# A change to a kernel

A Trainium2 kernel in Tile. Each change is traced through the code before it is run; then its result is given, and at the end why.

## The inputs

From the reference program:

~~~python
D_MODEL = 1024
BATCH = 1
SEQ = 256
DEPTH = 1
N_MIXERS = 4
NORM_EPS = 1e-6
GLA_HEADS = 4
GLA_DK = D_MODEL // 2
GLA_DV = D_MODEL
GLA_RANK = 16
GLA_TAU = 16.0
GLA_CHUNK = 64
GLA_IN = 2 * GLA_DK + 2 * GLA_DV + GLA_RANK
RWKV_HEAD = 64
RWKV_HEADS = D_MODEL // RWKV_HEAD
RWKV_DECAY_RANK = 64
RWKV_A_RANK = 64
RWKV_GATE_RANK = 128
RWKV_GN_EPS = 64e-5
RWKV_SHIFT_MIXES = 6
SB_HEADS = 16
SB_HEAD_DIM = D_MODEL // SB_HEADS
SB_BLOCK = 128
ML_HEADS = 4
ML_DK = D_MODEL // 2
ML_DV = D_MODEL
ML_CHUNK = 64
ML_IN = 2 * ML_DK + 2 * ML_DV + 2 * ML_HEADS
FFN_DIM = 2816
CONV_WIDTH = 3
ATT_HEADS = 8
ATT_HEAD_DIM = 128
KV_LATENT = 256
IDX_HEADS = 8
IDX_DIM = 64
TOPK_MAX = 256
Q_BLOCK = 128
ATT_SCALE = ATT_HEAD_DIM ** -0.5
INDEX_SCALE = (IDX_HEADS ** -0.5) * (IDX_DIM ** -0.5)
DN_HEADS = 8
DN_DK = 128
DN_DV = 128
CONV_WIDTH_2 = 4
CHUNK = 64
N_GROUPS = 4
EXPERTS_PER_GROUP = 8
N_EXPERTS = N_GROUPS * EXPERTS_PER_GROUP
EXPERT_TOPK = 2
EXPERT_FF = 512
MOE_BLOCK = 128
def setup_inputs(seed=0):
    out = dict(first_inputs(seed))
    for name, value in second_inputs(seed + 1).items():
        if name != "x":
            out[name + "_2"] = value
    return out
def setup_inputs(seed=0):
    import zlib
    import numpy as np
    out = dict(_drawn_inputs(seed))
    spreads = {}
    factors = {'l0_gla_out_norm': 2.958,
     'l0_norm2': 2.858,
     'l0_ffn_conv_b': 2.822,
     'b_ada_2': 3.515,
     'kv_norm_g_2': 7.494,
     'dn_norm_g_2': 31.643}
    for name, (base, spread) in spreads.items():
        noise = np.random.default_rng([zlib.crc32(name.encode()), seed]).standard_normal(out[name].shape)
        drawn = base * np.exp(spread * noise) if base else spread * noise
        out[name] = jnp.asarray(drawn.astype(out[name].dtype))
    for name, factor in factors.items():
        out[name] = (out[name] * factor).astype(out[name].dtype)
    return out
~~~

## The kernel

This version passes the check below. Parts that the changes do not touch are left out, as marked.

~~~python
import itertools
from contextlib import ExitStack
import numpy as np
import concourse.bass as bass
import concourse.tile as tile
from concourse import mybir
F32 = mybir.dt.float32
F32R = mybir.dt.float32r
I32 = mybir.dt.int32
AF = mybir.ActivationFunctionType
ALU = mybir.AluOpType
AX = mybir.AxisListType.X
PSUM = bass.MemoryType.PSUM
DRAM = bass.MemoryType.DRAM
T, D = 256, 1024
FF = 2816
NE = 32
CAP = 64
NRAW, NHI, NLO = 6, 4, 4
N_WO, N_UP, DN_ADA = 5, 4, range(18)
BIG = 1e30
ALPHA = float(2.0 ** 0.25)
ATT_SCALE = 128.0 ** -0.5
IDX_SCALE = (8.0 ** -0.5) * (64.0 ** -0.5)
C_COLS = {}
# ... lines 26 to 28 left out
    same = (s // 64) == (t // 64)
# ... lines 30 to 44 left out
    for tb in range(2):
# ... lines 46 to 56 left out
CONST = constants()
N_KEEP = C_COLS["u16"][0]
V_SIZES = [("gcw", 66), ("ucw", 66), ("gcb", 22), ("ucb", 22), ("cvw", 96), ("c", 8), ("bada", 48), ("fn", 8), ("lg", 8),
           ("lb", 8)]
V_COLS = {}
# ... lines 62 to 65 left out
V_N = _o
R_NAMES = ["norm1", "out_norm", "norm2", "ln_g1", "ln_b1"]
R_N = len(R_NAMES) * 1024
S_SIZES = [("kvg", 256), ("dng", 128), ("alog", 8), ("dtb", 8)]
S_COLS = {}
# ... lines 71 to 74 left out
S_N = _o
def build(tc, I, out, dbg=None):
    nc = tc.nc
    with ExitStack() as ctx:
        _build(ctx, tc, nc, I, out, dbg or {})
def _build(ctx, tc, nc, I, out, dbg):
    pe, act, dve, pool = nc.tensor, nc.scalar, nc.vector, nc.gpsimd
    keep = ctx.enter_context(tc.tile_pool(name="keep", bufs=1))
    wp = ctx.enter_context(tc.tile_pool(name="wp", bufs=3))
    resp = ctx.enter_context(tc.tile_pool(name="resp", bufs=2))
    xsp = ctx.enter_context(tc.tile_pool(name="xsp", bufs=1))
    smp = ctx.enter_context(tc.tile_pool(name="smp", bufs=4))
    pm = ctx.enter_context(tc.tile_pool(name="pm", bufs=4, space=PSUM))
    ps = ctx.enter_context(tc.tile_pool(name="ps", bufs=4, space=PSUM))
    dp = ctx.enter_context(tc.tile_pool(name="dp", bufs=1, space=DRAM))
    def tap(name, ap):
        if name in dbg:
            nc.sync.dma_start(out=dbg[name], in_=ap)
    def bank(pool_=None, name="bank"):
        p = ps if pool_ is None else pool_
        return p.tile([128, 512], F32, tag="b", name=name)
    xres = resp.tile([128, 2, 1024], F32, tag="res", name="xres")
    cst = keep.tile([128, N_KEEP], F32, name="cst")
    rstk = ExitStack()
    rp = rstk.enter_context(tc.tile_pool(name="early", bufs=1, side="right", reuse_waits="tile"))
    cst2 = rp.tile([128, CONST.shape[1] - N_KEEP], F32, name="cst2")
    junks = ExitStack()
    junkp = junks.enter_context(tc.tile_pool(name="junkp", bufs=2, side="right", reuse_waits="tile"))
    adas = ExitStack()
    adap = adas.enter_context(tc.tile_pool(name="ada", bufs=1))
    gla = ExitStack()
    gp = gla.enter_context(tc.tile_pool(reuse_waits="tile", name="gla", bufs=1))
    def g4(shape, name):
        return gp.tile([128] + list(shape), F32, tag="g4", name=name, bufs=8)
# ... lines 109 to 115 left out
    mhalf = keep.tile([128, 32], F32, name="mhalf")
    pool.memset(mhalf, -0.5)
    vec = rp.tile([128, V_N], F32, name="vec")
    svec = rp.tile([128, S_N], F32, name="svec")
    def C(n):
        o, s = C_COLS[n]
        return cst[:, o:o + s] if o < N_KEEP else cst2[:, o - N_KEEP:o - N_KEEP + s]
    def V(n):
        o, s = V_COLS[n]
        return vec[:, o:o + s]
    def SV(n):
        o, s = S_COLS[n]
        return svec[:, o:o + s]
    ident = C("ident")
    def row(n, pl, eng=None, **kw):
        r = pl.tile([128, 1024], F32, name="row_" + n, **kw)
        i = R_NAMES.index(n)
        (eng or pool).dma_start(out=r, in_=I["rows"][i * 1024:(i + 1) * 1024].partition_broadcast(128))
        return r
    lo_last, hi_last, raw_last = [None], [None], [None]
    pins = []
    def wload(src, kn, cn):
        raw = wp.tile([128, kn, cn], F32, tag="raw", name="raw", bufs=NRAW)
        raw_last[0] = nc.sync.dma_start(out=raw, in_=src).ins
        lo = wp.tile([128, kn, cn], F32R, tag="lo", name="wlo", bufs=NLO)
        hi = wp.tile([128, kn, cn], F32R, tag="hi", name="whi", bufs=NHI)
        with ExitStack() as st:
            if pins:
                for i in pins.pop(0):
                    st.enter_context(tc.issue_after(i))
            hi_last[0] = act.activation(out=hi, in_=raw, func=AF.Copy).ins
            lo_last[0] = dve.tensor_tensor(out=lo, in0=raw, in1=hi.bitcast(F32), op=ALU.subtract).ins
        return hi, lo
    def kslice(w, k0, kn, c0, cn):
        return w[k0 * 128:(k0 + kn) * 128, c0:c0 + cn].rearrange("(k p) n -> p k n", p=128)
    mm_last = [None]
    def mm3(o, ah, al, bh, bl, start, stop, **kw):
        pe.matmul(o, lhsT=ah, rhs=bh, start=start, stop=False, **kw)
        pe.matmul(o, lhsT=ah, rhs=bl, start=False, stop=False, **kw)
        mm_last[0] = pe.matmul(o, lhsT=al, rhs=bh, start=False, stop=stop, **kw).ins
# ... lines 156 to 169 left out
    def linA_(xs, w, K, c0, sink, head=1, tail=1, fine=1):
        xh, xl = xs
        KT = K // 128
        for ct in range(2):
            p = [bank(pm) for _ in range(2)]
            def part(tb, k0, kn, hi, lo, cs=slice(0, 512)):
                ts = slice(tb * 128, (tb + 1) * 128)
                for k in range(kn):
                    kk = k0 + k
                    mm3(p[tb][:, cs], xh[:, kk, ts], xl[:, kk, ts], hi[:, k, cs], lo[:, k, cs], kk == 0, kk == KT - 1, skip_group_check=fine > 1)
# ... lines 180 to 199 left out
    def turns(*gens):
        gens = list(gens)
        while gens:
            for g in list(gens):
                try:
                    next(g)
                    yield
                except StopIteration:
                    gens.remove(g)
    def run(*gens):
        for _ in turns(*gens):
            pass
    def linA(*a, **k):
        run(linA_(*a, **k))
    def linB(*a, **k):
        run(linB_(*a, **k))
    def xtile(slot, dt=F32, name="xt", shape=(8, 256)):
        return xsp.tile([128] + list(shape), dt, tag=f"x{slot}", name=name)
    def split_pair(h, l):
        return xtile(h, F32R, "xh"), xtile(l, F32R, "xl")
    def tsplit_block(src, tb, xs, scale=1.0, kqs=(0, 1)):
        xh, xl = xs
        for kq in kqs:
# ... lines 223 to 234 left out
    def rsqrt(ms, eps, n):
        a = smp.tile([128, n], F32, tag="rs_a", name="rs_a")
        r = smp.tile([128, n], F32, tag="rs_r", name="rs_r")
        dve.tensor_scalar(out=a, in0=ms, scalar1=eps, scalar2=None, op0=ALU.add)
        pool.tensor_tensor(out=r, in0=a, in1=mhalf[:, :n], op=ALU.pow)
        return r
    def junk():
        return junkp.tile([128, 516], F32, tag="junk", name="junk")
    def rms_stat(src, n, scale):
        if n <= 512:
            ms = smp.tile([128, 1], F32, tag="ms", name="ms")
            act.activation(out=junk()[:, :n], in_=src, func=AF.Square, scale=scale, accum_out=ms)
            return rsqrt(ms, 1e-6, 1)
        m2 = smp.tile([128, 2], F32, tag="ms2", name="ms2")
        for i in range(2):
            half_stat(m2, i, src[:, i * 512:(i + 1) * 512])
        return half_rms(m2)
    def half_stat(m2, i, src):
        act.activation(out=junk()[:, :512], in_=src, func=AF.Square, scale=1 / 32.0, accum_out=m2[:, i:i + 1])
    def half_rms(m2):
        a = smp.tile([128, 1], F32, tag="rs_a1", name="rs_a1")
        r = smp.tile([128, 1], F32, tag="rs_r1", name="rs_r1")
        dve.scalar_tensor_tensor(out=a, in0=m2[:, 0:1], scalar=1e-6, in1=m2[:, 1:2], op0=ALU.add, op1=ALU.add)
        pow_last[0] = pool.tensor_tensor(out=r, in0=a, in1=mhalf[:, :1], op=ALU.pow).ins
        return r
    xs1 = split_pair(0, 1)
    def norm_split(src, g, tmp, tb, xs, r):
        for c in range(2):
            cs = slice(c * 512, (c + 1) * 512)
            dve.scalar_tensor_tensor(out=tmp[:, cs], in0=src[:, cs], scalar=r, in1=g[c], op0=ALU.mult, op1=ALU.mult)
        return tsplit_block(tmp, tb, xs)
    n1h = n1[:, 0:512], n1[:, 512:1024]
    va = gp.tile([128, 2, 1024], F32, name="va")
    def sink_v(ct, tb, p):
        act.activation(out=va[:, tb, ct * 512:(ct + 1) * 512], in_=p, func=AF.Copy)
    gv = linA_(xs1, I["l0_gla_w_in"], 1024, 1024, sink_v, head=2)
    r1 = rms_stat(xres[:, 0], 1024, 1 / 32.0), rms_stat(xres[:, 1], 1024, 1 / 32.0)
    for tb in range(2):
# ... lines 273 to 279 left out
    condT = adap.tile([128, 8], F32, name="condT")
    ada_acc = {}
    modT = adap.tile([128, 6, 8], F32, name="modT")
    def ada(m, kk):
        raw = wp.tile([128, 1024], F32, tag="raw", name="raw_a", bufs=NRAW)
        nc.sync.dma_start(out=raw, in_=I["w_ada_2"][0][kk * 128:(kk + 1) * 128, m * 1024:(m + 1) * 1024])
        if kk == 0:
            ada_acc[m] = adap.tile([128, 1024], F32, tag="ada", name="ada_acc")
# ... lines 288 to 310 left out
    def adas_():
        while ada_todo:
            ada(*ada_todo.pop(0))
            yield
    ada_gen = adas_()
    def ada_with(g):
        for _ in g:
            next(ada_gen, None)
            yield
    rowscr = dp.tile([9, 1024], F32, name="rowscr")
    ro = adap.tile([128, 9, 8], F32, name="ro")
    gbt = keep.tile([128, 2, 8], F32, name="gbt")
    sh1_, sc1_, gt1_, sh2_, sc2_, gt2_ = (modT[:, m] for m in range(6))
    def rows_out(n0, n):
        p = bank()
        pe.transpose(p[0:n * 8, 0:128], ro[:, n0:n0 + n].rearrange("p n j -> p (n j)"), ident)
        oT = adap.tile([n * 8, 128], F32, name=f"oT{n0}")
        dve.tensor_copy(out=oT, in_=p[0:n * 8, 0:128])
        pool.dma_start(out=rowscr[n0:n0 + n].rearrange("n (j c) -> (n j) c", j=8), in_=oT)
    def rows_a():
        dve.scalar_tensor_tensor(out=ro[:, 0], in0=sc1_, scalar=1.0, in1=V("fn"), op0=ALU.add, op1=ALU.mult)
        dve.tensor_scalar(out=ro[:, 1], in0=V("fn"), scalar1=ALPHA, scalar2=None, op0=ALU.mult)
        dve.tensor_copy(out=ro[:, 2], in_=sh1_)
        rows_out(0, 3)
    def rows_b():
        dve.tensor_scalar(out=ro[:, 3], in0=gt1_, scalar1=1.0, scalar2=None, op0=ALU.add)
        dve.tensor_scalar(out=ro[:, 4], in0=gt2_, scalar1=1.0, scalar2=None, op0=ALU.add)
        dve.scalar_tensor_tensor(out=ro[:, 5], in0=sc2_, scalar=1.0, in1=V("lg"), op0=ALU.add, op1=ALU.mult)
        dve.scalar_tensor_tensor(out=ro[:, 6], in0=sc2_, scalar=1.0, in1=V("lb"), op0=ALU.add, op1=ALU.mult)
        dve.tensor_tensor(out=ro[:, 6], in0=ro[:, 6], in1=sh2_, op=ALU.add)
        dve.tensor_scalar(out=ro[:, 7], in0=V("lg"), scalar1=ALPHA, scalar2=None, op0=ALU.mult)
        dve.tensor_scalar(out=ro[:, 8], in0=V("lb"), scalar1=ALPHA, scalar2=None, op0=ALU.mult)
        dve.tensor_copy(out=gbt, in_=ro[:, 5:7])
        rows_out(3, 6)
    def spread(src, n, ct, p=None):
        more, p = p is not None, bank() if p is None else p
        for j in range(4):
            r = n * 8 + ct * 4 + j
            pe.matmul(p[:, j * 128:(j + 1) * 128], lhsT=ident[0:src.shape[0], r:r + 1].to_broadcast([src.shape[0], 128]), rhs=src,
                      start=not more or j == 0, stop=not more, skip_group_check=more)
        return p
    def spread_to(out, src, n):
        for ct in range(2):
            act.activation(out=out[:, ct * 512:(ct + 1) * 512], in_=spread(src, n, ct), func=AF.Copy)
        return out
    def scrow(src, name, pl, **kw):
        r = pl.tile([128, 1024], F32, name=name, **kw)
        pool.dma_start(out=r, in_=src.partition_broadcast(128))
        return r
    with gla:
        w = I["l0_gla_w_in"]
        wup = gp.tile([17, 512], F32, name="wup")
# ... lines 363 to 365 left out
        al = gp.tile([32, 256], F32, name="al")
# ... lines 367 to 369 left out
        def sink_q(ct, p):
            act.activation(out=qT[:, ct * 2:ct * 2 + 2], in_=p, func=AF.Copy, scale=128.0 ** -0.5)
        def sink_k(ct, p):
            hs = slice(ct * 2, ct * 2 + 2)
            act.activation(out=kT[:, hs], in_=p, func=AF.Copy)
            for t in (en, ed):
                dve.tensor_tensor(out=t[:, hs], in0=t[:, hs], in1=kT[:, hs], op=ALU.mult)
        def sink_r(ct, tb, p):
            s = slice(ct * 512, (ct + 1) * 512)
            g = gp.tile([128, 512], F32, tag="gr", name="gr", bufs=2)
            act.activation(out=g, in_=p, func=AF.Silu)
            dve.tensor_tensor(out=og[tb][:, s], in0=og[tb][:, s], in1=g, op=ALU.mult)
            if ct == 0:
                tsplit_block(og[tb], tb, xs2, kqs=(0,))
# ... lines 384 to 390 left out
        for tb in range(2):
# ... lines 392 to 395 left out
        for tb in range(2):
# ... lines 397 to 423 left out
        for _ in range(GR):
            next(gr)
        after = mm_last[0]
        scT = g4([2, 4, 128], "scT")
        ket = g4([2, 4, 128], "ket")
        for tb in range(2):
# ... lines 430 to 442 left out
        for _ in range(GR2):
            next(gr)
        after = mm_last[0]
        S = [None] * 4
        og = []
        for tb in range(2):
            og.append(g4([1024], "og"))
            for h in range(4):
# ... lines 451 to 454 left out
                for half in range(2):
# ... lines 456 to 460 left out
                    if n < 3:
                        sp = bank()[:, 0:256]
                        pe.matmul(sp, lhsT=ket[rs, tb, h], rhs=va[rs, tb, vs], start=True, stop=True)
                        sn = gp.tile([128, 256], F32, tag=f"S{h}", name=f"S{h}", bufs=2)
# ... lines 465 to 473 left out
        for tb in range(2):
            tsplit_block(og[tb], tb, xs2, kqs=(1,))
    x1 = resp.tile([128, 2, 1024], F32, tag="res", name="x1")
    def sink_res(xin, xout, m2, more=None):
        def f(ct, tb, p):
            s = slice(ct * 512, (ct + 1) * 512)
            dve.tensor_tensor(out=xout[:, tb, s], in0=p, in1=xin[:, tb, s], op=ALU.add)
            half_stat(m2[tb], ct, xout[:, tb, s])
            if more:
                more(tb, s)
        return f
    def ms2s():
        return [smp.tile([128, 2], F32, tag="ms2", name="ms2") for _ in range(2)]
    m2x1 = ms2s()
    scr = [[dp.tile([8 * 16512], F32, name=f"scr{i}{hg}") for hg in range(2)] for i in range(2)]
    xs3 = split_pair(0, 1)
    hst = ExitStack()
    hp_ = hst.enter_context(tc.tile_pool(reuse_waits="tile", name="hrow", bufs=1))
    with tc.tile_pool(reuse_waits="tile", name="ffn", bufs=2) as fp:
        n2 = row("norm2", fp, bufs=1)
        xn2 = [fp.tile([128, 1024], F32, tag="xn", name="xn2") for _ in range(2)]
        def gained(tb, s):
            if s.start == 0:
                dve.tensor_tensor(out=xn2[tb][:, s], in0=x1[:, tb, s], in1=n2[:, s], op=ALU.mult)
# ... lines 498 to 503 left out
        for tb in range(2):
# ... lines 505 to 515 left out
        hh = fp.tile([128, 22, 256], F32R, name="hh", bufs=1)
        hl = fp.tile([128, 22, 256], F32R, name="hl", bufs=1)
# ... lines 518 to 523 left out
        def conv(p, c, ch, cw, cb, o):
            wv = V(cw).rearrange("p (j c) -> p j c", j=3)
            act.activation(out=o, in_=p[:, c], func=AF.Identity, scale=wv[:, 2, ch:ch + 1], bias=V(cb)[:, ch:ch + 1])
            dve.scalar_tensor_tensor(out=o[:, 1:], in0=p[:, c, :255], scalar=wv[:, 1, ch:ch + 1], in1=o[:, 1:],
                                     op0=ALU.mult, op1=ALU.add)
            dve.scalar_tensor_tensor(out=o[:, 2:], in0=p[:, c, :254], scalar=wv[:, 0, ch:ch + 1], in1=o[:, 2:],
                                     op0=ALU.mult, op1=ALU.add)
        for i in range(11):
            gu = {}
            def sink(nm, cw, cb):
                def f(ct, p):
                    o = fp.tile([128, 2, 256], F32, tag=nm, name=nm)
                    for c in range(2):
                        conv(p, c, i * 2 + c, cw, cb, o[:, c])
                    gu[nm] = o
                return f
# ... lines 540 to 548 left out
        xp = resp.tile([128, 2, 1024], F32, tag="res", name="xp")
        h1 = [fp.tile([128, 1024], F32, tag="xn", name=f"h1{i}") for i in range(2)]
        m2xp = ms2s()
        def scaled(tb, s):
            dve.tensor_tensor(out=h1[tb][:, s], in0=xp[:, tb, s], in1=sc1[:, s], op=ALU.mult)
# ... lines 554 to 567 left out
        for tb in range(2):
# ... lines 569 to 576 left out
    def sink_z(ct, tb, p):
        zv = ytok[tb].rearrange("p (h t) -> p h t", h=8)[:, ct * 4:ct * 4 + 4]
        act.activation(out=zv, in_=h4(p), func=AF.Silu)
        pool.tensor_tensor(out=zv, in0=zv, in1=SV("dng")[:, None, :].to_broadcast([128, 4, 128]), op=ALU.mult)
    gz = linA_(xsh, w, 1024, 4952, sink_z, head=ZH)
    for _ in range(ZH):
        next(gz)
    x2 = xp
    with tc.issue_after(lo_last[0]):
        for tb in range(2):
# ... lines 587 to 591 left out
    dst = dstk.enter_context(tc.tile_pool(reuse_waits="tile", name="second", bufs=1))
    dnk = ExitStack()
    dnp = dnk.enter_context(tc.tile_pool(reuse_waits="tile", name="dn", bufs=1))
    sbc = ExitStack()
    sb = sbc.enter_context(tc.tile_pool(reuse_waits="tile", name="idx", bufs=1))
    def q4(shape=(128, 4, 256), name="q4", bufs=1):
        return sb.tile(list(shape), F32, tag=name, name=name, bufs=bufs)
    cqk = [dst.tile([128, 8, 256], F32, tag="cq", name="cqk0")]
    ytok = [dnp.tile([128, 1024], F32, name=f"ytok{i}") for i in range(2)]
    bc4 = lambda ap: ap[:, :, None].to_broadcast([128, 4, 128])
    mg = resp.tile([128, 2, 1024], F32, tag="res", name="mg")
    g1_ = dst.tile([128, 2, 1024], F32, name="g1_")
    def sink_g(t):
        def f(ct, tb, p):
            act.activation(out=t[:, tb, ct * 512:(ct + 1) * 512], in_=p, func=AF.Tanh, scale=0.5)
        return f
    def sink_b(t, fin):
        def f(ct, tb, p):
            g = t[:, tb, ct * 512:(ct + 1) * 512]
            dve.scalar_tensor_tensor(out=g, in0=g, scalar=1.0, in1=p, op0=ALU.add, op1=ALU.mult)
            if fin:
                dve.tensor_tensor(out=g, in0=g, in1=g1_[:, tb, ct * 512:(ct + 1) * 512], op=ALU.add)
        return f
    kidx = sb.tile([128, 256], F32, name="kidx")
    smT = sb.tile([128, 256], F32, name="smT")
    def sink_sm(ct, p):
        act.activation(out=kidx[0:64], in_=p[0:64, 0], func=AF.Copy)
        act.activation(out=smT[64:96], in_=p[64:96, 0], func=AF.Copy)
    linB(xsh, I["wsm"], 0, 128, sink_sm)
    pool.dma_start(out=kidx[64:128], in_=kidx[0:64])
    smt = sb.tile([128, 2, 24], F32, name="smt")
    p = bank()
    for tb in range(2):
# ... lines 625 to 631 left out
        for tb in range(2):
# ... lines 633 to 636 left out
    for tb in range(2):
        r = rms_stat(pv[:, tb], 256, 1 / 16.0)
        dve.scalar_tensor_tensor(out=kv[:, tb], in0=pv[:, tb], scalar=r, in1=SV("kvg"), op0=ALU.mult, op1=ALU.mult)
    kvh = dst.tile([128, 2, 256], F32R, name="kvh")
    kvl = dst.tile([128, 2, 256], F32R, name="kvl")
# ... lines 642 to 644 left out
        for tb in range(2):
# ... lines 646 to 650 left out
    wi = sb.tile([128, 2, 8], F32, name="wi")
    dve.tensor_scalar(out=wi, in0=smt[:, :, 0:8], scalar1=IDX_SCALE, scalar2=None, op0=ALU.mult)
    mb = []
    for tb in range(2):
        Sk = 128 * (tb + 1)
        acc = sb.tile([128, 256], F32, tag="iacc", name="iacc", bufs=2)
        for h in range(8):
# ... lines 658 to 660 left out
            rl = sb.tile([128, 256], F32, tag="rl", name="rl", bufs=3)
# ... lines 662 to 668 left out
        v0 = sb.tile([128, 256], F32, tag="tkv", name="tkv", bufs=2)
        v1 = sb.tile([128, 256], F32, tag="tkv", name="tkw", bufs=2)
# ... lines 671 to 674 left out
        for it in range(8):
            m8 = sb.tile([128, 8], F32, tag="m8", name="m8", bufs=2)
            dve.max(out=m8, in_=v0[:, :Sk])
            dve.match_replace(out=v0[:, :Sk], in_to_replace=m8, in_values=v0[:, :Sk], imm_value=-3e38)
        m = dst.tile([128, 256], F32, tag="mb", name="mb", bufs=2)
# ... lines 680 to 682 left out
    cqk.append(xtile(0, name="cqk1"))
    cvs = xtile(1, name="cvs")
    def dn_conv(hg, *others):
        cv = {"q": cqk[hg][:, 0:4], "k": cqk[hg][:, 4:8], "v": cvs[:, hg * 4:hg * 4 + 4]}
        ssq = smp.tile([128, 2, 2, 4], F32, tag="ssq", name="ssq", bufs=2)
        convs = []
        for i, (nm, base) in enumerate((("q", 0), ("k", 8), ("v", 16))):
# ... lines 690 to 714 left out
        def allc():
            for g in convs:
                yield from g
        return cv, ssq, turns(allc(), *others)
    def s16(name, n=8):
        return dst.tile([128, 2, n], F32, name=name)
    b8 = lambda ap: ap[:, None, :].to_broadcast([128, 2, 8])
    av, bv = smt[:, :, 8:16], smt[:, :, 16:24]
    za = sb.tile([128, 2, 8], F32, name="za")
    zb = sb.tile([128, 2, 8], F32, name="zb")
# ... lines 725 to 730 left out
    ea = sb.tile([128, 8], F32, name="ea")
# ... lines 732 to 734 left out
    be = s16("be")
# ... lines 736 to 738 left out
    GG = s16("GG", 16)
    p = bank()
    pv = p[:, 0:32].rearrange("p (t c) -> p t c", t=2)
    for tb in range(2):
# ... lines 743 to 745 left out
    G, GL = GG[:, :, 0:8], GG[:, :, 8:16]
# ... lines 747 to 751 left out
    wr = sb.tile([128, 8, 36], F32, name="wr")
    pool.dma_start(out=wr, in_=I["wr"].rearrange("(k p) n -> p k n", p=128))
    wgb = [keep.tile([128, 8, 36], F32, name="wg"), sb.tile([128, 8, 36], F32, name="wb")]
    wgs = sb.tile([128, 2, 36], F32, name="wgs")
    wst = keep.tile([128, 2, 36], F32, name="wst")
# ... lines 757 to 766 left out
    sb = sbc.enter_context(tc.tile_pool(reuse_waits="tile", name="dnb", bufs=1))
    def dtile(shape, name, bufs=1):
        return sb.tile([128] + list(shape), F32, tag=name, name=name, bufs=bufs)
    def turned(src):
        p = bank()
        for h in range(4):
            pe.transpose(h4(p)[:, h], src[:, h:h + 1].to_broadcast([128, 128]), ident)
        return p
    def dn_prep_a(hg, cv, ssq):
# ... lines 776 to 778 left out
        rqk = smp.tile([128, 2, 2, 4], F32, tag="rqk", name="rqk", bufs=2)
# ... lines 780 to 784 left out
        bk = smp.tile([128, 2, 4], F32, tag="bk", name="bk", bufs=2)
        kg = smp.tile([128, 2, 4], F32, tag="kg", name="kg", bufs=2)
        kt_ = smp.tile([128, 2, 4], F32, tag="kt", name="kt", bufs=2)
# ... lines 788 to 790 left out
        AT = dtile((2, 4, 128), "AT")
        qkT = dst.tile([128, 2, 4, 128], F32, tag="qkT", name="qkT", bufs=2)
        gl = smp.tile([128, 2, 4, 2], F32, tag="gl", name="gl", bufs=2)
        for tb in range(2):
# ... lines 795 to 824 left out
        W = dtile((512,), "am", 2)[0:64, 0:256].rearrange("p (a b) -> p a b", a=16)
# ... lines 826 to 834 left out
    def dn_prep_b(hg, d, others, n):
# ... lines 836 to 838 left out
        TT = dtile((2, 4, 128), "TT")
# ... lines 840 to 842 left out
        for tb in range(2):
# ... lines 844 to 853 left out
        for _ in itertools.islice(others, n):
            pass
        nwT = kbg
        for tb in range(2):
# ... lines 858 to 862 left out
        for l in (4, 5):
# ... lines 864 to 868 left out
            for tb in range(2):
                am = dtile((4, 128), "am", 2)
                pool.tensor_tensor(out=am, in0=AT[:, tb], in1=C(f"m{l}")[:, None, :].to_broadcast([128, 4, 128]), op=ALU.mult)
                X = dtile((4, 128), "X", 2)
# ... lines 873 to 878 left out
            for tb in range(2):
                X = Xs[tb]
# ... lines 881 to 889 left out
        for tb in range(2):
# ... lines 891 to 895 left out
    def dn_chunks(hg, d):
# ... lines 897 to 899 left out
        for n in range(4):
# ... lines 901 to 921 left out
            def inter(start):
                for h in range(4):
                    pe.matmul(pov[rs, h], lhsT=qd[:, h, n * 64:(n + 1) * 64], rhs=St[:, h], start=start and h == 0, stop=False, skip_group_check=True)
# ... lines 925 to 933 left out
            if half == 1:
# ... lines 935 to 938 left out
                ms = smp.tile([128, 4], F32, tag="ms4", name="ms4", bufs=2)
                dve.tensor_reduce(out=ms, in_=jv, op=ALU.add, axis=AX)
                dve.tensor_scalar(out=ms, in0=ms, scalar1=1 / 128.0, scalar2=1e-6, op0=ALU.mult, op1=ALU.add)
                rr = smp.tile([128, 4], F32, tag="rr4", name="rr4", bufs=2)
# ... lines 943 to 952 left out
    qa = dst.tile([128, 8, 256], F32, tag="cq", name="qa")
    def sink_qa(ct, p):
        act.activation(out=qa[:, ct * 2:ct * 2 + 2], in_=p, func=AF.Copy)
    kth, vat = [], []
    def kv_():
        wuk, wuv = (I[n][0].rearrange("h (k p) d -> p (h k) d", p=128) for n in ("w_uk_2", "w_uv_2"))
        for hp in range(4):
            if hp % 2 == 0:
                hi, lo = wload(wuk[:, hp * 4:hp * 4 + 8], 8, 128)
                kth.append(dst.tile([128, 4, 256], F32, tag="qkT", name="kth", bufs=2))
# ... lines 963 to 985 left out
    def more():
        yield from linA_(xsh, w, 1024, 7000, sink_g(g1_))
        yield from linB_(xsh, w, 0, 1024, sink_qa)
        yield from kv_()
# ... lines 990 to 994 left out
    for tb in range(2):
# ... lines 996 to 1001 left out
    pre = ctx.enter_context(tc.tile_pool(reuse_waits="tile", name="pre", bufs=1, side="right"))
    rowsT = pre.tile([48, 128], F32, name="rowsT")
    pool.dma_start(out=rowsT, in_=rowscr[3:9].rearrange("n (j c) -> (n j) c", j=8))
    sbc = ExitStack()
    sb = sbc.enter_context(tc.tile_pool(reuse_waits="tile", name="att", bufs=1))
# ... lines 1007 to 1009 left out
        for nm in ("w_gate_2", "w_up_2"):
# ... lines 1011 to 1048 left out
    def load(d, s):
        with tc.issue_after(piece_last[0]) if piece_last[0] else ExitStack():
            piece_last[0] = nc.sync.dma_start(out=d, in_=s).ins
    def wpiece(n=1):
        for _ in range(n):
# ... lines 1054 to 1059 left out
            if len(slot) == 2:
                parts = []
                for pl, tg, bf in slot:
                    pl = mp if pl == "pf" else pl
                    parts.append(pl.tile([128, 1024], F32, tag=tg, name="wmoe", bufs=bf))
            else:
                pl, tg, bf = slot
                pl = mp if pl == "pf" else pl
                t = pl.tile([128, 2048], F32, tag=tg, name="wmoe", bufs=bf)
# ... lines 1069 to 1081 left out
    yatt = xtile(1, F32R, "yatth"), sb.tile([128, 8, 256], F32R, name="yattl")
    def att_p(tb, hp):
# ... lines 1084 to 1093 left out
        mx = smp.tile([128, 2], F32, tag="mx", name="mx")
        dve.tensor_reduce(out=mx, in_=s, op=ALU.max, axis=AX)
        dve.tensor_scalar(out=mx, in0=mx, scalar1=-1.0, scalar2=None, op0=ALU.mult)
        sums = smp.tile([128, 2], F32, tag="sums", name="sums")
# ... lines 1098 to 1132 left out
    for _ in linA_(ydn, I["w_br_dn_2"][0], 1024, 0, sink_b(g1_, False)):
        if cnt[0] < NPE:
            wpiece()
    for i, _ in enumerate(linA_(yatt, I["w_br_att_2"][0], 1024, 0, sink_b(mg, True))):
# ... lines 1137 to 1142 left out
    mp = ctx2.enter_context(tc.tile_pool(reuse_waits="tile", name="moe", bufs=2))
    xsm = split_pair(1, 2)
    for tb in range(2):
        tsplit_block(mg[:, tb], tb, xsm, scale=0.5)
    gt1 = spread_to(mp.tile([128, 1024], F32, name="gt1", tag="xg", bufs=1), rowsT, 0)
    gbi = mp.tile([128, 2, 2, 4], F32, name="gbi", bufs=1)
    for n in range(2):
        pool.dma_start(out=gbi[:, n], in_=rowscr[5 + n].rearrange("(q p k) -> p q k", q=2, k=4))
    def mt(shape, name):
        return mp.tile([128] + list(shape), F32, name=name, bufs=1)
    lst = [smp.tile([128, 4, 6], F32, tag="bnst", name="bnst") for _ in range(2)]
    v3 = resp.tile([128, 2, 1024], F32, tag="res", name="v3")
    v3T = mp.tile([128, 8, 256], F32, tag="pf", name="v3T", bufs=NPF)
# ... lines 1156 to 1169 left out
        def more():
            p = bank()
            pv = p.rearrange("p (k t) -> p k t", k=4)
            for i, k in enumerate(ks):
                pe.transpose(pv[:, i], v3[:, tb, k * 128:(k + 1) * 128], ident)
            act.activation(out=v3T[:, ks[0]:ks[-1] + 1, tb * 128:(tb + 1) * 128], in_=pv[:, 0:len(ks)], func=AF.Copy)
            yield 1
            for k in ks:
                pe.matmul(plg[tb][:, 0:36], lhsT=v3T[:, k, tb * 128:(tb + 1) * 128], rhs=wgb[0][:, k], start=k == 0, stop=k == 7)
# ... lines 1179 to 1183 left out
        for _ in old:
            pass
    wpiece(N1 - cnt[0])
    def lstat(st):
        mvv = smp.tile([128, 2], F32, tag="bnmv", name="bnmv")
        dve.bn_aggr(out=mvv, in_=st)
        return mvv[:, 0:1], rsqrt(mvv[:, 1:2], 1e-5, 1)
    halves = [slice(0, 512), slice(512, 1024)]
    lg = mt([2, 36], "lg")
    mrs = []
# ... lines 1194 to 1198 left out
    sel_last = [None]
    n3h, n3l = (xtile(i, F32R, nm, (2, 2, 4, 128)) for i, nm in ((1, "n3h"), (2, "n3l")))
    pkq = lambda ap: ap.rearrange("p (c k) -> p k c", k=4)
    def route(tb):
        m, r = lstat(lst[tb])
        nm = smp.tile([128, 1], F32, tag="nm", name="nm")
        dve.scalar_tensor_tensor(out=nm, in0=m, scalar=-1.0, in1=r, op0=ALU.mult, op1=ALU.mult)
        l = lg[:, tb]
        dve.scalar_tensor_tensor(out=l, in0=wst[:, 0], scalar=nm, in1=wst[:, 1], op0=ALU.mult, op1=ALU.add)
        with ExitStack():
            dve.scalar_tensor_tensor(out=l, in0=plg[tb][:, 0:36], scalar=r, in1=l, op0=ALU.mult, op1=ALU.add)
        for q, cs in enumerate(halves):
            act.activation(out=n3[:, tb, cs], in_=v3[:, tb, cs], func=AF.Identity, scale=r, bias=nm)
            act.activation(out=n3h[:, tb, q], in_=pkq(n3[:, tb, cs]), func=AF.Copy)
        kg, e = kg_[:, tb], el[:, tb]
# ... lines 1214 to 1223 left out
        sel_last[0] = dve.tensor_scalar(out=sel[:, tb], in0=ke[:, tb], scalar1=k8[:, tb, 1:2], scalar2=None, op0=ALU.is_ge).ins
        for q, cs in enumerate(halves):
            dve.tensor_tensor(out=n3l[:, tb, q], in0=pkq(n3[:, tb, cs]), in1=n3h[:, tb, q].bitcast(F32), op=ALU.subtract)
        p = bank()
        if tb:
            pe.matmul(p[:, 0:32], lhsT=C("ones"), rhs=sel[:, 0], start=True, stop=False)
        i = pe.matmul(p[:, 0:32], lhsT=C("lall"), rhs=sel[:, tb], start=tb == 0, stop=True)
        dve.scalar_tensor_tensor(out=pos[:, tb], in0=sel[:, tb], scalar=-1000.0, in1=p[:, 0:32], op0=ALU.mult, op1=ALU.add)
        return i.ins
    def onehots(g, tb):
        return dve.tensor_tensor(out=dms[g][:, tb], in0=pos[:, tb, 4 * g:4 * g + 4, None].to_broadcast([128, 4, 64]),
                                 in1=C("io64")[:, None, :].to_broadcast([128, 4, 64]), op=ALU.is_equal).ins
    chain = [None]
    def inorder(f, *a, **k):
        with tc.issue_after(chain[0]) if chain[0] else ExitStack():
            i = f(*a, **k).ins
        if started:
            chain[0] = i
    started = []
    def pick(pv, g, ff, tb):
        q, k = ff // 4, ff % 4
        for i, n in enumerate((n3h, n3l)):
            inorder(pe.matmul, pv, lhsT=n[:, tb, q, k], rhs=dms[g][:, tb].rearrange("p e c -> p (e c)"),
                    start=tb == 0 and i == 0 and ff % 2 == 0, stop=tb == 1 and i == 1, skip_group_check=True)
    def pk(p, ff):
        return p[ff // 2][:, ff % 2 * 256:ff % 2 * 256 + 256]
    def dtile_():
        return mp.tile([128, 2, 4, 64], F32R, tag="dm", name="dm", bufs=1)
# ... lines 1252 to 1264 left out
    Gp = mp.tile([128, 2, 16, 4], F32R, name="Gp", bufs=1)
    def gates():
        eg = mt([2, 4], "eg")
        m1, m2 = m8[:, :, 0], m8[:, :, 1]
        dve.tensor_tensor(out=eg, in0=lg[:, :, 0:4], in1=bt(mg_, 4), op=ALU.subtract)
        act.activation(out=eg, in_=eg, func=AF.Exp)
        gp_ = mt([2], "gp")
        dve.tensor_reduce(out=gp_, in_=eg, op=ALU.add, axis=AX)
        p2 = mt([2], "p2")
        dve.tensor_tensor(out=p2, in0=m2, in1=m1, op=ALU.subtract)
        act.activation(out=p2, in_=p2, func=AF.Exp)
        ee = el
        dve.tensor_tensor(out=ee, in0=el, in1=bt(m1, 32), op=ALU.subtract)
        act.activation(out=ee, in_=ee, func=AF.Exp)
        dve.tensor_tensor(out=ee, in0=ee, in1=sel, op=ALU.mult)
# ... lines 1280 to 1283 left out
        for tb in range(2):
            v = Gm[:, tb].rearrange("p (r e) -> p r e", e=2)
            dve.tensor_copy(out=Gp[:, tb, :, 0:2], in_=v)
            dve.tensor_tensor(out=Gp[:, tb, :, 2:4], in0=v, in1=Gp[:, tb, :, 0:2].bitcast(F32), op=ALU.subtract)
        tap("Gm", Gm)
    def gather(g):
# ... lines 1290 to 1294 left out
        xg = mp.tile([128, 8, 256], F32, tag="xg", name="xg", bufs=1)
        for ff in range(8):
            if g and ff % 2 == 0:
                p = bank()
                pf_ = [p[:, 0:256], p[:, 256:512]]
                for i in range(2):
                    for tb in range(2):
                        pick(pf_[i], g, ff + i, tb)
            pv = pk(picked, ff) if g == 0 else pf_[ff % 2]
            g_, b_ = (gbi[:, n, ff // 4, ff % 4:ff % 4 + 1] for n in range(2))
            if ff % 2:
                dve.tensor_scalar(out=xg[:, ff], in0=pv, scalar1=g_, scalar2=b_, op0=ALU.mult, op1=ALU.add)
            else:
                act.activation(out=xg[:, ff], in_=pv, func=AF.Identity, scale=g_, bias=b_)
        if g == 0:
            with tc.issue_after(idm):
# ... lines 1311 to 1314 left out
        for q in range(2):
            for tb in range(2):
                d = dm[:, tb, 2 * q:2 * q + 2].bitcast(F32).rearrange("p e c -> p (e c)")
                inorder(pe.transpose, pv[:, q, tb], d, ident)
        for q in range(2):
            for tb in range(2):
                d = dm[:, tb, 2 * q:2 * q + 2].rearrange("p e c -> p (e c)")
                inorder(pe.matmul, pg[:, 4 * q:4 * q + 4], lhsT=d, rhs=Gp[:, tb, 2 * g + q], start=tb == 0 and q == 0, stop=tb == 1, skip_group_check=True)
        cT = mp.tile([128, 2, 2, 128], F32R, tag="cT", name="cT", bufs=2)
        act.activation(out=cT, in_=pv, func=AF.Copy)
        gs = mp.tile([128, 2], F32, tag="gs", name="gs", bufs=2)
# ... lines 1326 to 1329 left out
    NP = NE // 2
# ... lines 1331 to 1338 left out
    novi = mp.tile([1, 1], I32, name="novi", bufs=1)
    dve.tensor_copy(out=novi, in_=p[0:1, 0:1])
    dve.tensor_tensor(out=gov, in0=gov, in1=Gm, op=ALU.mult)
    normT = mp.tile([16, 128], F32, name="normT", bufs=1)
    pool.dma_start(out=normT, in_=I["rows"][3072:5120].rearrange("(q c) -> q c", q=16))
    def overflow():
        def wdyn(src):
            t = mp.tile([128, 512], F32, tag="dm", name="wdyn", bufs=1)
            pool.dma_start(out=t, in_=src)
            return t
        o = early("ov")
        started.clear()
        chain[0] = None
        a, hk, hT = o[:, 0:512], o[:, 512:640], h4(o[:, 512:1024])
        nover = nc.values_load(novi[0:1, 0:1], min_val=0, max_val=1024)
        with tc.If(nover > 0):
            with tc.For_i(0, NE, 1) as e:
                for tb in range(2):
                    for nm in ("w_gate_2", "w_up_2"):
                        gu = bank()
                        for f in range(8):
                            t = wdyn(I[nm][0, bass.ds(e, 1), f // 4 * 512:f // 4 * 512 + 512, :].rearrange("o (p k) n -> p (o k) n", k=4)[:, f % 4])
                            p = bank()
                            for i, n in enumerate((n3h, n3l)):
                                pe.matmul(p[:, 0:128], lhsT=n[:, tb, f // 4, f % 4].bitcast(F32), rhs=ident, start=i == 0, stop=i == 1)
                            act.activation(out=hk, in_=p[:, 0:128], func=AF.Identity, scale=gbi[:, 0, f // 4, f % 4:f % 4 + 1], bias=gbi[:, 1, f // 4, f % 4:f % 4 + 1])
                            pe.matmul(gu, lhsT=hk, rhs=t, start=f == 0, stop=f == 7)
                        if nm == "w_gate_2":
                            act.activation(out=a, in_=gu, func=AF.Silu)
                        else:
                            dve.tensor_tensor(out=a, in0=a, in1=gu, op=ALU.mult)
                    p = bank()
                    pv = p.rearrange("p (k t) -> p k t", k=4)
                    for k in range(4):
                        pe.transpose(pv[:, k], a[:, k * 128:(k + 1) * 128], ident)
                    act.activation(out=hT, in_=pv, func=AF.Copy)
                    py = [bank() for _ in range(2)]
                    for kk in range(4):
                        for ct, cs in enumerate(halves):
                            t = wdyn(I["w_down_2"][0, bass.ds(e, 1), kk * 128:(kk + 1) * 128, cs].rearrange("o p n -> p (o n)"))
                            pe.matmul(py[ct], lhsT=hT[:, kk], rhs=t, start=kk == 0, stop=kk == 3)
                    for ct, cs in enumerate(halves):
                        dve.scalar_tensor_tensor(out=a, in0=py[ct], scalar=gov[:, tb, bass.ds(e, 1)], in1=gt2[:, cs], op0=ALU.mult, op1=ALU.mult)
                        pe.matmul(yps[tb][ct], lhsT=ident, rhs=a, start=False, stop=False, skip_group_check=True)
            stats(0)
    fst = [smp.tile([128, 2, 6], F32, tag="bnst", name="bnst") for _ in range(2)]
    hst_ = []
    def early(name):
        return mp.tile([128, 1024], F32, tag="early", name=name, bufs=3)
    def four():
        return early("few").rearrange("p (a n) -> p a n", a=4)
    def gate_up(pr, xg):
        gps = {}
        off = pr % 2 * 128
        for nm in ("w_gate_2", "w_up_2"):
            p = bank()
            for k in range(8):
                for e in range(2):
                    inorder(pe.matmul, p[e * 64:e * 64 + 64], lhsT=xg[:, k, off + e * 64:off + e * 64 + 64], rhs=wt[pr, nm, e, k], start=k == 0, stop=k == 7)
            gps[nm] = p
            if nm == "w_gate_2":
                while late_:
                    late_.pop(0)()
# ... lines 1402 to 1407 left out
    def turn(hs_, last=False):
        p = bank()
        pv = p.rearrange("p (k t) -> p k t", k=4)
        for k in range(4):
            inorder(pe.transpose, pv[:, k], hs_[:, k // 2 * 256 + k % 2:k // 2 * 256 + 256:2], ident)
        hT = mp.tile([128, 4, 128], F32, tag="xg", name="hT", bufs=1) if last else h4(hst_[0][:, 1])
        act.activation(out=hT, in_=pv, func=AF.Copy)
        return hT
    late_ = []
    def down(pr, hT, cT, gs):
        q = pr % 2
        for c, cs in enumerate(halves):
            yp = bank()
            for k in range(4):
                for e in range(2):
                    es = slice(e * 64, e * 64 + 64)
                    inorder(pe.matmul, yp[es], lhsT=hT[:, k, es], rhs=wt[pr, "w_down_2", e, k][:, cs], start=k == 0, stop=k == 3)
            dve.scalar_tensor_tensor(out=yp, in0=yp, scalar=gs[:, q:q + 1], in1=gt2[:, cs], op0=ALU.mult, op1=ALU.mult)
            y2 = mp.tile([128, 2, 512], F32R, tag="early", name="y2", bufs=3)
            act.activation(out=y2[:, 0], in_=yp, func=AF.Copy)
            dve.tensor_tensor(out=y2[:, 1], in0=yp, in1=y2[:, 0].bitcast(F32), op=ALU.subtract)
            def combine(c=c, y2=y2):
                for tb in range(2):
                    for i in range(2):
                        inorder(pe.matmul, yps[tb][c], lhsT=cT[:, q, tb], rhs=y2[:, i], start=False, stop=False, skip_group_check=True)
            late_.append(combine)
            if c == 1:
                late_.pop(0)()
    def stats(c):
        for tb in range(2):
            dve.bn_stats(out=fst[tb][:, c], in_=yps[tb][c])
    def spare(shape, dt, name):
        return pre.tile([128] + shape, dt, tag="pe", name=name, bufs=NPE)
    def down_end(pr, hT, cT, gs, pl, hTl, cTl, gsl):
        q = pr % 2
        yp = [bank() for _ in range(2)]
        for k in range(4):
            for e in range(2):
                es = slice(e * 64, e * 64 + 64)
                for c, cs in enumerate(halves):
                    inorder(pe.matmul, yp[c][es], lhsT=hT[:, k, es], rhs=wt[pr, "w_down_2", e, k][:, cs], start=k == 0, stop=k == 3)
        ys = []
        for c, cs in enumerate(halves):
            dve.scalar_tensor_tensor(out=yp[c], in0=yp[c], scalar=gs[:, q:q + 1], in1=gt2[:, cs], op0=ALU.mult, op1=ALU.mult)
            ys.append(spare([2, 512], F32R, "y2e"))
            act.activation(out=ys[c][:, 0], in_=yp[c], func=AF.Copy)
            dve.tensor_tensor(out=ys[c][:, 1], in0=yp[c], in1=ys[c][:, 0].bitcast(F32), op=ALU.subtract)
        few = spare([4, 256], F32, "few")
        ql = pl % 2
        for c in range(2):
            yl = bank()
            for k in range(4):
                for e in range(2):
                    es = slice(e * 64, e * 64 + 64)
                    inorder(pe.matmul, yl[es], lhsT=hTl[:, k, es], rhs=wt[pl, "w_down_2", e, k, c], start=k == 0, stop=k == 3)
                if c == 0 and k == 1:
                    for cc in range(2):
                        for tb in range(2):
                            for i in range(2):
                                inorder(pe.matmul, yps[tb][cc], lhsT=cT[:, q, tb], rhs=ys[cc][:, i], start=False, stop=False, skip_group_check=True)
            for d in range(2):
                s = slice(d * 256, d * 256 + 256)
                ye = few[:, 2 * c + d]
                dve.scalar_tensor_tensor(out=ye, in0=yl[:, s], scalar=gsl[:, ql:ql + 1], in1=gt2[:, c * 512 + d * 256:c * 512 + d * 256 + 256], op0=ALU.mult, op1=ALU.mult)
                for tb in range(2):
                    yq = yps[tb][c][:, s]
                    inorder(pe.matmul, yq, lhsT=cTl[:, ql, tb].bitcast(F32), rhs=ye, start=False, stop=True, skip_group_check=True)
            if c == 0:
                stats(c)
    todo = None
    started.append(1)
    for pr in range(NP):
# ... lines 1480 to 1482 left out
        if last:
            lgb = [spread_to(wp.tile([128, 1024], F32, tag="raw", name="lgb", bufs=NRAW), normT, n) for n in range(2)]
# ... lines 1485 to 1487 left out
        if pr == 1:
            yps = [[bank(pm) for _ in range(2)] for _ in range(2)]
            for ct in range(2):
                for tb in range(2):
                    spread(rowsT, 5, ct, yps[tb][ct])
            gt2 = spread_to(early("gt2"), rowsT, 1)
        if pr == RES:
            for ct in range(2):
                pa = spread(rowsT, 4, ct)
                few = four()
                for tb in range(2):
                    for q in range(0, 512, 256):
                        ax = few[:, tb * 2 + q // 256]
                        dve.tensor_tensor(out=ax, in0=n3[:, tb, ct * 512 + q:ct * 512 + q + 256], in1=pa[:, q:q + 256], op=ALU.mult)
                        inorder(pe.matmul, yps[tb][ct][:, q:q + 256], lhsT=ident, rhs=ax, start=False, stop=False, skip_group_check=True)
        if last:
            down_end(*todo, pr, turn(hs_, True), *back)
            overflow()
            stats(1)
# ... lines 1507 to 1510 left out
    mrs = [lstat(fst[tb]) for tb in range(2)]
    fin = xtile(2, name="fin", shape=(2, 1024))
    nm1 = smp.tile([128, 1], F32, tag="nm", name="nm1")
    dve.scalar_tensor_tensor(out=nm1, in0=mrs[1][0], scalar=-1.0, in1=mrs[1][1], op0=ALU.mult, op1=ALU.mult)
    for c, cs in enumerate(halves):
        act.activation(out=fin[:, 1, cs], in_=yps[1][c], func=AF.Identity, scale=mrs[1][1], bias=nm1)
    for tb, c in ((1, 0), (0, 0), (0, 1), (1, 1)):
        v, cs = fin[:, tb, halves[c]], halves[c]
        if tb == 0:
            dve.scalar_tensor_tensor(out=v, in0=yps[tb][c], scalar=mrs[tb][0], in1=lgb[0][:, cs], op0=ALU.subtract, op1=ALU.mult)
            dve.scalar_tensor_tensor(out=v, in0=v, scalar=mrs[tb][1], in1=lgb[1][:, cs], op0=ALU.mult, op1=ALU.add)
        else:
            eng = (pool, dve)[c]
            eng.tensor_tensor(out=v, in0=v, in1=lgb[0][:, cs], op=ALU.mult)
            eng.tensor_tensor(out=v, in0=v, in1=lgb[1][:, cs], op=ALU.add)
        nc.sync.dma_start(out=out[0, tb * 128:(tb + 1) * 128, cs], in_=v)
NPE, NPF, N1 = 6, 3, 19
GR, GR2 = 0, 3
RES = 4
FIRST, EP = 11, 2
RA, RB = 5, 2
TA, TB = 1, 2
BA, AHD = (0, 2), 3
# ... lines 1534 to 1536 left out
    def fm(a, n):
        return a.reshape(-1, n, 128).transpose(2, 0, 1).reshape(128, -1)
# ... lines 1539 to 1557 left out
DIRECT = ["x", "l0_gla_w_in", "l0_gla_w_out", "l0_ffn_w_up", "l0_ffn_w_down", "w_ada_2", "w_in_2", "w_uk_2",
          "w_uv_2", "w_br_att_2", "w_br_dn_2", "w_out_2", "w_gate_2", "w_up_2", "w_down_2"]
def kernel(**inputs):
    import concourse.bacc as _bacc
    from concourse.bass_utils import run_bass_kernel_spmd as _run
    nc = _bacc.Bacc("TRN2", target_bir_lowering=False, num_devices=1, dynamic_dma_scratch_size=4096)
    arrays, I = {}, {}
    for n, a in pack(inputs).items():
        arrays[f"in_{n}_dram"] = a
        I[n] = nc.dram_tensor(f"in_{n}_dram", a.shape, mybir.dt.from_np(a.dtype), kind="ExternalInput").ap()
    out = nc.dram_tensor("out_0_dram", (1, T, D), F32, kind="ExternalOutput").ap()
# ... lines 1569 to 1573 left out
~~~

## The check

Each version is built for the chip and then run in the instruction-level simulator with its race detector on. The run must end, and the outputs must be finite and agree with the reference within bounds. A version can fail by a data race, a semaphore race, a deadlock, NaN or inf, wrong values, a read of memory that it has not written, or a refusal by the build. The simulator fills memory that was never written with NaN and refuses most reads of bytes that still belong to an earlier tile. Tile gives a tile its slot at its first write; tiles of one tag take their slots in the order in which the code first writes them, while other ready work may be reordered; a deadlock over slots is found when the kernel is built. The race detector takes semaphore waits and drains, with what follows from them, as order. Queue order serves between TensorE's matmuls and transposes, except in the row-tile case below; on another engine it does not order a compute instruction's write after an earlier compute instruction's read, whatever the distance. It also counts as data races, when nothing orders them, two engines on one PSUM bank and 32-partition quadrant, reads included; two matmuls from different row tiles of one tiling mode into one bank and quadrant; and two Pool instructions in which different Q7 cores both read or both write the same 16 partitions, the cores being counted from each operand's start partition. A wait on an engine's compute instruction covers its earlier compute instructions. Most reads of SBUF or PSUM bytes last written under another tensor's name are refused, padding included.

## Change 1, to the kernel above

~~~diff
--- before.py
+++ after.py
@@ -1380,7 +1380,7 @@
                     for ct, cs in enumerate(halves):
                         dve.scalar_tensor_tensor(out=a, in0=py[ct], scalar=gov[:, tb, bass.ds(e, 1)], in1=gt2[:, cs], op0=ALU.mult, op1=ALU.mult)
                         pe.matmul(yps[tb][ct], lhsT=ident, rhs=a, start=False, stop=False, skip_group_check=True)
-            stats(0)
+            ending()
     fst = [smp.tile([128, 2, 6], F32, tag="bnst", name="bnst") for _ in range(2)]
     hst_ = []
     def early(name):
@@ -1436,6 +1436,24 @@
     def stats(c):
         for tb in range(2):
             dve.bn_stats(out=fst[tb][:, c], in_=yps[tb][c])
+    def ending():
+        for c in range(2):
+            stats(c)
+        mrs = [lstat(fst[tb]) for tb in range(2)]
+        nm1 = smp.tile([128, 1], F32, tag="nm", name="nm1")
+        dve.scalar_tensor_tensor(out=nm1, in0=mrs[1][0], scalar=-1.0, in1=mrs[1][1], op0=ALU.mult, op1=ALU.mult)
+        for c, cs in enumerate(halves):
+            act.activation(out=fin[:, 1, cs], in_=yps[1][c], func=AF.Identity, scale=mrs[1][1], bias=nm1)
+        for tb, c in ((1, 0), (0, 0), (0, 1), (1, 1)):
+            v, cs = fin[:, tb, halves[c]], halves[c]
+            if tb == 0:
+                dve.scalar_tensor_tensor(out=v, in0=yps[tb][c], scalar=mrs[tb][0], in1=lgb[0][:, cs], op0=ALU.subtract, op1=ALU.mult)
+                dve.scalar_tensor_tensor(out=v, in0=v, scalar=mrs[tb][1], in1=lgb[1][:, cs], op0=ALU.mult, op1=ALU.add)
+            else:
+                eng = (pool, dve)[c]
+                eng.tensor_tensor(out=v, in0=v, in1=lgb[0][:, cs], op=ALU.mult)
+                eng.tensor_tensor(out=v, in0=v, in1=lgb[1][:, cs], op=ALU.add)
+            nc.sync.dma_start(out=out[0, tb * 128:(tb + 1) * 128, cs], in_=v)
     def spare(shape, dt, name):
         return pre.tile([128] + shape, dt, tag="pe", name=name, bufs=NPE)
     def down_end(pr, hT, cT, gs, pl, hTl, cTl, gsl):
@@ -1454,8 +1472,8 @@
             dve.tensor_tensor(out=ys[c][:, 1], in0=yp[c], in1=ys[c][:, 0].bitcast(F32), op=ALU.subtract)
         few = spare([4, 256], F32, "few")
         ql = pl % 2
-        for c in range(2):
-            yl = bank()
+        yls = [bank() for _ in range(2)]
+        for c, yl in enumerate(yls):
             for k in range(4):
                 for e in range(2):
                     es = slice(e * 64, e * 64 + 64)
@@ -1467,13 +1485,11 @@
                                 inorder(pe.matmul, yps[tb][cc], lhsT=cT[:, q, tb], rhs=ys[cc][:, i], start=False, stop=False, skip_group_check=True)
             for d in range(2):
                 s = slice(d * 256, d * 256 + 256)
-                ye = few[:, 2 * c + d]
-                dve.scalar_tensor_tensor(out=ye, in0=yl[:, s], scalar=gsl[:, ql:ql + 1], in1=gt2[:, c * 512 + d * 256:c * 512 + d * 256 + 256], op0=ALU.mult, op1=ALU.mult)
-                for tb in range(2):
-                    yq = yps[tb][c][:, s]
-                    inorder(pe.matmul, yq, lhsT=cTl[:, ql, tb].bitcast(F32), rhs=ye, start=False, stop=True, skip_group_check=True)
-            if c == 0:
-                stats(c)
+                dve.scalar_tensor_tensor(out=few[:, 2 * c + d], in0=yl[:, s], scalar=gsl[:, ql:ql + 1], in1=gt2[:, c * 512 + d * 256:c * 512 + d * 256 + 256], op0=ALU.mult, op1=ALU.mult)
+        for c in range(2):
+            for tb in range(2):
+                for d in range(2):
+                    inorder(pe.matmul, yps[tb][c][:, d * 256:d * 256 + 256], lhsT=cTl[:, ql, tb].bitcast(F32), rhs=few[:, 2 * c + d], start=False, stop=True, skip_group_check=True)
     todo = None
     started.append(1)
     for pr in range(NP):
@@ -1501,29 +1517,14 @@
                         dve.tensor_tensor(out=ax, in0=n3[:, tb, ct * 512 + q:ct * 512 + q + 256], in1=pa[:, q:q + 256], op=ALU.mult)
                         inorder(pe.matmul, yps[tb][ct][:, q:q + 256], lhsT=ident, rhs=ax, start=False, stop=False, skip_group_check=True)
         if last:
+            fin = xtile(2, name="fin", shape=(2, 1024))
             down_end(*todo, pr, turn(hs_, True), *back)
+            ending()
             overflow()
-            stats(1)
             break
         if todo is not None:
             down(*todo)
         todo = pr, turn(hs_), *back
-    mrs = [lstat(fst[tb]) for tb in range(2)]
-    fin = xtile(2, name="fin", shape=(2, 1024))
-    nm1 = smp.tile([128, 1], F32, tag="nm", name="nm1")
-    dve.scalar_tensor_tensor(out=nm1, in0=mrs[1][0], scalar=-1.0, in1=mrs[1][1], op0=ALU.mult, op1=ALU.mult)
-    for c, cs in enumerate(halves):
-        act.activation(out=fin[:, 1, cs], in_=yps[1][c], func=AF.Identity, scale=mrs[1][1], bias=nm1)
-    for tb, c in ((1, 0), (0, 0), (0, 1), (1, 1)):
-        v, cs = fin[:, tb, halves[c]], halves[c]
-        if tb == 0:
-            dve.scalar_tensor_tensor(out=v, in0=yps[tb][c], scalar=mrs[tb][0], in1=lgb[0][:, cs], op0=ALU.subtract, op1=ALU.mult)
-            dve.scalar_tensor_tensor(out=v, in0=v, scalar=mrs[tb][1], in1=lgb[1][:, cs], op0=ALU.mult, op1=ALU.add)
-        else:
-            eng = (pool, dve)[c]
-            eng.tensor_tensor(out=v, in0=v, in1=lgb[0][:, cs], op=ALU.mult)
-            eng.tensor_tensor(out=v, in0=v, in1=lgb[1][:, cs], op=ALU.add)
-        nc.sync.dma_start(out=out[0, tb * 128:(tb + 1) * 128, cs], in_=v)
 NPE, NPF, N1 = 6, 3, 19
 GR, GR2 = 0, 3
 RES = 4
~~~

### Trace

1. The diff, hunk by hunk.
   - Hunk 1: inside `tc.If(nover > 0)`, after the expert loop, `stats(0)` becomes `ending()`. It touches `fst`, `yps` (four `pm` banks), `fin`, `lgb`, `smp` tags and `out`.
   - Hunk 2: new function `ending()`, holding both `stats` calls, the `lstat` pair, `nm1`, the `fin` arithmetic and the four output DMAs.
   - Hunk 3: in `down_end`, `yls` holds two `ps` banks, tag "b". The `few` products now run in the loop over `yls`.
   - Hunk 4: the 8 `cTl` matmuls into `yps` move after both `yl` groups, and `stats(c)` leaves `down_end`.
   - Hunk 5: `fin = xtile(2, ...)` (pool `xsp`, tag "x2") is requested before `down_end`. `ending()` is called before `overflow()`, and `stats(1)` and the old tail are removed.

2. Names. `ending` is a closure over `fin`, `lgb`, `fst`, `yps` and `halves`. `lgb` is assigned under `if last:` at the head of the last trip, `fin` in the later `if last:`, and `fst` before the loop. The first call comes after all of these. `mrs` and `nm1` are local to `ending`. Nothing is undefined.

3. Banks in `down_end`. Could four live "b" tiles, `yp[0]`, `yp[1]`, `yls[0]`, `yls[1]`, run out of `ps` (bufs=4)? A slot is taken at first write. The first-write order is the bank in `turn(hs_, True)`, then `yp[0]`, `yp[1]`, `yls[0]`, `yls[1]`. The fourth tile before `yls[1]` is `turn`'s bank, whose last reader is `act.activation(out=hT, in_=pv, ...)`. That result feeds `hTl`, read by the very matmuls that fill `yls[0]`, so it does not hang on anything later. The bank count closes.

4. The `inorder` chain in `down_end`. The order is 16 `yp` matmuls, then `yls[0]` k=0..1, the 8 combine matmuls on `ys`, `yls[0]` k=2..3, `yls[1]` k=0..3, and finally the 8 `cTl` matmuls. `ys[c]` needs `yp[c]`, which is earlier in the chain. `few[:, 2*c+d]` needs `yl`, also earlier than the `cTl` matmuls. With c=1, d=1 the index is 3 and the `gt2` columns are 768 to 1023; the target `yps[tb][1][:, 256:512]` matches. The sums are unchanged and the chain has no backward edge.

5. Accumulation after `stop=True`. `overflow` adds `pe.matmul(yps[tb][ct], lhsT=ident, rhs=a, start=False, ...)` after an earlier reading of `yps`. The Trainium skill's PSUM page states that a matmul without `first_mm` adds where the bit is set, and that reads by other engines do not alter the bits. So a second `ending()` in the If would read base plus overflow, and would rewrite all of `out`. The values are as intended.

6. `smp` slots. `fst` tiles have tag "bnst": two `lst` and two `fst` make four of four, and the second `bn_stats` rewrites the same tiles. "bnmv" sees two from `route`, two from the first `ending`, two from the second. With 4 slots the last two take `route`'s, whose printed readers are done by then. "nm" has two from `route`, then one and one. These fit.

7. Engines and operands in `ending`. `pool.tensor_tensor` takes `fin` and `lgb`, both SBUF. The PSUM operands go to DVE and ACT only, one PSUM input each. `bn_stats` and the two activations touch `yps[1][c]` from different engines, and Tile serializes same-bank pairs. The operands are legal.

8. The moved `fin`. Who else holds "x2"? `xtile` is `xsp.tile([128] + list(shape), dt, tag=f"x{slot}", ...)`, and `xsp` is opened with `bufs=1`, so tag "x2" has one slot. The printed holders at the end are `xsm = split_pair(1, 2)` and then `n3h, n3l = (xtile(i, F32R, nm, (2, 2, 4, 128)) for i, nm in ((1, "n3h"), (2, "n3l")))`. So `n3l` is on "x2", written in `route` by `dve.tensor_tensor(out=n3l[:, tb, q], ...)`. It fills 2·2·4·128·4 = 8192 bytes per partition, as does `fin` at 2·1024·4. Only one of them can live there.

9. When is `n3l` last read? Is `pick` in `gather` the end of it? No: `overflow` contains `for i, n in enumerate((n3h, n3l)): pe.matmul(p[:, 0:128], lhsT=n[:, tb, f // 4, f % 4].bitcast(F32), rhs=ident, ...)`. The If is decided at run time, so those instructions are traced whatever `nover` will be. A tile's release depends on all its accessors, so `n3l` frees "x2" only after the If block.

10. When is `fin` first written? Before the change `fin` was requested and written after `overflow()`, so the release preceded it. Now the first `ending()` stands before `overflow()`, and its `act.activation(out=fin[:, 1, cs], in_=yps[1][c], ...)` is the first write. That write needs the "x2" slot, thus the release of `n3l`, thus the If block.

11. Can the scheduler run the If block ahead of that write? The block is scheduled as one unit. It holds `pe.matmul(yps[tb][ct], ...)`, which writes banks that the first `ending()` reads: `act.activation(out=fin[:, 1, cs], in_=yps[1][c])` for tb=1 and `dve.scalar_tensor_tensor(out=v, in0=yps[tb][c], ...)` for tb=0. A write after those reads must wait for them. The block also holds the second `ending()`, which writes the same `fin` and `out` after the first did. So the block waits on the first `ending()`.

12. The cycle is then: first write of `fin` → slot "x2" → release of `n3l` → If block with the `n3l` reads → first `ending()`, which includes that write of `fin`. Could another slot serve? `bufs=1`, and the tag string is fixed at "x2" by the argument 2. Could a later tile of "x2" between `n3l` and `fin` have already forced `n3l` out? That would meet the same `overflow` reads and, if the If block had to wait for it, would have failed in the version that passes. The left-out parts of `route`, `gather` and `gate_up` can only add accessors, not remove the printed one.

13. Remaining places. The `wdyn` tile on "dm", `early("ov")` on "early" with bufs=3, and the `started.clear()` / `chain[0] = None` pair are untouched; `ending` issues nothing through `inorder`. The two sets of DMAs to `out` write the same DRAM ranges, and Tile tracks that write after write.

14. Weighing. The arithmetic, banks, chain and small tiles hold. The early write of `fin` on the single "x2" slot while `n3l` must still be read in `overflow` makes instructions wait on each other in a ring, on every schedule, and does not depend on the data. It would be met while the kernel is built, before any value is computed. The forecast is a slot deadlock.

Verdict before the run: it deadlocks (chance of passing: 4 in 100).

### Result

The version deadlocked.

~~~text
DeadlockException: Deadlock detected!
Tile fin_9653 (needed by I-9749, InstTensorScalarPtr from kernel.py::1450) is waiting for a slot of tag 'x2' of pool 'xsp' (bufs=1); all of that tag's slots are held by n3l_7361.
If the tiles on a line above must be live at the same time, raise bufs= for their tag or give some of them another tag.
  line 1570, in kernel: with tile.TileContext(nc) as tc:
~~~

## Trying a fix

Steps 8 to 12 found this: `fin_9653`, needed by I-9749, is `fin`, and `n3l_7361` is the `n3l` that fills the one slot of 'x2' until `overflow()` ends. A repair must give `fin` 8192 bytes that `overflow()` does not read; tag "x0" likely does.

~~~diff
--- before.py
+++ after.py
@@ -1518,5 +1518,5 @@
                         inorder(pe.matmul, yps[tb][ct][:, q:q + 256], lhsT=ident, rhs=ax, start=False, stop=False, skip_group_check=True)
         if last:
-            fin = xtile(2, name="fin", shape=(2, 1024))
+            fin = xtile(0, name="fin", shape=(2, 1024))
             down_end(*todo, pr, turn(hs_, True), *back)
             ending()
~~~

The tag "x0" already has 8192 bytes from `cqk1`, so no space is added. No printed tile that `overflow()` reads is on it, so its last holder, perhaps `n3` or a weight piece, should be free before the first `ending()`. The risks are a left-out holder of "x0" such as `gov`, and a fault hidden behind the deadlock, in the second `ending()` inside the If. Both look smaller than the chance that it passes. Chance of passing: 80 in 100.

The patched version passed the check.

The run confirms that `fin` can be written while `n3l` keeps its slot, and that tag "x0" serves; no chip run was made. The patch cures the fault and keeps the whole change. That "x0" was free was a guess at left-out lines; the passing build bears it out, not which tile held it. `fin` now waits for the last holder of "x0". Two 4096-byte tiles from `spare` might be another place; that was not run.

## Why change 1 failed

The rule that decides the case: a tile gets its slot at its first write, as the check's description says, and a tag with one slot gives it only once the tile before has been released. Reads inside the `tc.If` count towards that release whatever `nover` is. In the earlier passing kernel `fin` was first written after `overflow()`, so the release came first.

On a chip. The build stops while the instructions are being ordered, so no program exists and nothing reaches a chip.

The trace in hindsight. Steps 8 to 12 decided it.

Step 10 names `act.activation(out=fin[:, 1, cs], ...)` as the first write. That holds in code order, but the waiting instruction is an InstTensorScalarPtr, which fits the `dve.scalar_tensor_tensor(out=v, ...)` of the `tb == 0` branch; the cycle is the same.

Step 12 argued that a tile between `n3l` and `fin` "would have failed in the version that passes"; the message settles that doubt by naming `n3l` as holder.

The passing run of the patched version bears out the bank order of step 3 and the moved matmuls of step 4. For step 5 it shows that the second `ending()` can be built; whether the run took the branch is not printed, so the values it would write remain an argument from the code.

To carry over. When a change moves a tile's first write earlier past a conditional block, find which tile holds that tag's slot, whether the block still reads it, and whether the block must itself wait for the new tile's instructions; the two together make the ring. Reads inside a `tc.If` keep the slot even if the branch is never taken.
